# A change to a kernel

A Trainium2 kernel in raw Bass. Each change is traced through the code before it is run; then its result is given, and at the end why.

## The inputs

From the reference program:

~~~python
D_MODEL = 1024
BATCH = 1
SEQ = 256
DEPTH = 1
N_META = 16
POOL_WINDOWS = (2, 4, 8, 16)
N_POOL_GROUPS = 4
POOL_WIDTH = D_MODEL
POOL_GROUP_DIM = POOL_WIDTH // N_POOL_GROUPS
DN_HEADS = 8
DN_HEAD_DIM = 128
DN_WIDTH = DN_HEADS * DN_HEAD_DIM
CONV_WIDTH = 4
CHUNK = 64
N_EXPERT_GROUPS = 4
EXPERTS_PER_GROUP = 8
N_EXPERTS = N_EXPERT_GROUPS * EXPERTS_PER_GROUP
TOP_K_IN_GROUP = 2
D_FF_EXPERT = 512
NORM_EPS = 1e-6
PROJ_SPLITS = [POOL_WIDTH, POOL_WIDTH + 3 * DN_WIDTH, POOL_WIDTH + 4 * DN_WIDTH,
               POOL_WIDTH + 4 * DN_WIDTH + DN_HEADS, POOL_WIDTH + 4 * DN_WIDTH + 2 * DN_HEADS,
               POOL_WIDTH + 4 * DN_WIDTH + 2 * DN_HEADS + D_MODEL]
PROJ_COLS = POOL_WIDTH + 4 * DN_WIDTH + 2 * DN_HEADS + 2 * D_MODEL
kernel_name = "hybrid_pool_gdn_hiermoe_block"
~~~

The reference program's inputs, by name, type and shape:

~~~text
x: float32 [1, 256, 1024]
meta_tokens: float32 [16, 1024]
norm_mix_w: float32 [1, 1024]
w_in: float32 [1, 1024, 7184]
conv_w: float32 [1, 4, 3072]
pool_w: float32 [1, 4, 256, 256]
pool_scale: float32 [1, 1024]
a_log: float32 [1, 8]
dt_bias: float32 [1, 8]
dn_norm_w: float32 [1, 128]
w_out: float32 [1, 1024, 1024]
norm_ffn_w: float32 [1, 1024]
router_group_w: float32 [1, 1024, 4]
router_group_b: float32 [1, 4]
router_expert_w: float32 [1, 1024, 32]
router_expert_b: float32 [1, 32]
expert_w_gate: float32 [1, 4, 8, 1024, 512]
expert_w_up: float32 [1, 4, 8, 1024, 512]
expert_w_down: float32 [1, 4, 8, 512, 1024]
norm_final_w: float32 [1024]
~~~

## The kernel

This version passes the check below. Parts that the changes do not touch are left out, as marked.

~~~python
from contextlib import ExitStack
import numpy as np
import concourse.bass as bass
from concourse import mybir
F32 = mybir.dt.float32
F32R = mybir.dt.float32r
I32 = mybir.dt.int32
U32 = mybir.dt.uint32
ALU = mybir.AluOpType
ACT = mybir.ActivationFunctionType
AX = mybir.AxisListType
P = 128
D = 1024
KT = D // P
META = 16
SEQ = 256
TT = SEQ // P
# ... lines 18 to 31 left out
EXPERTS = GROUPS * PER_GROUP
FF = 512
# ... lines 34 to 39 left out
CHUNK = 4096
SLOTS = 64
# ... lines 42 to 44 left out
RINGS = 3
PAIRS = EXPERTS // 2
QUADS = EXPERTS // 4
PARTS = 4
ROOMS = 2
WIDE = 4 * SLOTS
LOOK = EXPERTS - 8
EARLY = [(1, 0), (1, 1), (1, 2)]
RING_AT = [0, 1, 8, 2, 6, 7, 3, 4, 5]
# ... lines 54 to 62 stand in the diff
ROW_CONV, ROW_MIX, ROW_POOL, ROW_DN, ROWS = 0, 96, 104, 112, 113
FIRST_PIECE = 13
PIECE_STEP = 3
# ... lines 66 to 71 left out
POOL_PARTS = 4
# ... lines 73 to 90 left out
def plan():
    ops, order_of = {}, []
    def op(key, eng, took, deps, due, gets=None, frees=(), table=None, land=0.0):
# ... lines 94 to 269 left out
    def give(key):
# ... lines 271 to 337 left out
SEQ_OF, WHERE, USES, _, _, _ = plan()
# ... lines 339 to 347 left out
def build_block(nc, x, meta_tokens, norm_mix_w, w_in, conv_w, pool_w, pool_scale, a_log, dt_bias, dn_norm_w,
# ... lines 349 to 351 left out
    with ctx:
# ... lines 353 to 363 left out
        S = Named()
        with nc.sbuf_tensor("ring", [P, 9, CHUNK], F32) as ring:
# ... lines 366 to 372 left out
        def take(n, rows=P):
# ... lines 374 to 376 left out
        def take_hall(n, rows=P):
# ... lines 378 to 394 left out
        def chunks(n, rows=CH):
# ... lines 396 to 408 left out
        def aliased(name, shape, dt=F32):
            with nc.sbuf_tensor(name, shape, dt) as t:
# ... lines 411 to 420 left out
        give = sb("give", [P, TT * P], F32R)
        give2 = sb("give2", [P, TT * P], F32R)
        gives = (give, give2)
        desk_at = [0]
        def lay(shape, rows=P):
# ... lines 426 to 444 left out
        spare = sb("spare", [P, CHUNK // 2])
        poolw = spare[:, 0:D].rearrange("p (g a c) -> p g a c", g=2, a=2)
        merged = aliased("merged", [P, KT, SEQ])
        ysb = aliased("ysb", [P, D])
        ylo = sb("ylo", [P, D], F32R)
        yhi = sb("yhi", [P, D], F32R)
        x0 = aliased("x0", [P, TT, D])
        xhi = sb("xhi", [P, TT, D], F32R)
        mhi = xhi[:].rearrange("p i d -> p (i d)")
# ... lines 454 to 460 stand in the diff
        eps = sb("eps", [P, 1])
        prm = take_hall(P)
        prmT = sb("prmT", [P, ROWS])
# ... lines 464 to 476 left out
        def plane(i, rows=CH, n=24):
            return small[0:rows, i, 0:n]
        def plane3(i, rows=CH):
            return (norms[0:rows, i - 32, :] if i >= 32 else small[0:rows, i, 0:24]).rearrange("p (c h) -> p c h", c=NC_)
        X_, AX_, E_, LN_, RL_, SP_, G_, EB_, BETA_, NBETA_, GAM_, EGAM_, CD_, KD_, GL_, SKB_ = range(16)
        MS_, RS_, OSS_, ORS_ = 16, 17, 18, 20
        RKK_, RK_, NB2_, SK2_, QE_ = 32, 33, 34, 35, 36
        banks = ctx.enter_context(nc.psum_tensor("banks", [P, 8, 512], F32))
        pb = [banks[:, i, :] for i in range(8)]
# ... lines 486 to 489 left out
        def lay_bench(shape):
            n = int(np.prod(shape))
            desk_at[0] += n
            assert desk_at[0] <= bench.shape[1], desk_at[0]
            v = bench[:, desk_at[0] - n:desk_at[0]]
            names = "abcd"[:len(shape)]
            return v if len(shape) == 1 else v.rearrange(f"p ({' '.join(names)}) -> p {' '.join(names)}", **dict(zip(names[1:], shape[1:])))
        Gd = spare[0:CH, D:D + LP].rearrange("p (c t) -> p c t", c=NC_)
        xgT = lay_bench([ROOMS, KT, WIDE])
# ... lines 499 to 509 stand in the diff
            return 4 + n % 3
        routw = spare[:, 0:KT * 36].rearrange("p (k n) -> p k n", k=KT)
        rbias = sb("rbias", [P, 36])
        before, every = give[:, 0:P], give[:, P:2 * P]
        ticks = sb("ticks", [P, TT, EXPERTS], F32R)[:]
        rs = sb("rs", [P, TT, 24])
        ru = sb("ru", [P, TT, 16], U32)
        iota_e = sb("iota_e", [P, EXPERTS])
# ... lines 518 to 524 stand in the diff
        gate_v = expert_w_gate[0].rearrange("g e (p k) f -> (g e) p (k f)", p=P)
        up_v = expert_w_up[0].rearrange("g e (p k) f -> (g e) p (k f)", p=P)
        down_v = expert_w_down[0].rearrange("g e (p j) d -> (g e) p (j d)", p=P)
        def filled(eng, key):
            b, n = WHERE[key]
            eng.wait_ge(full[b], n + 1)
            return pb[b]
        def taken(eng, key):
            b, n = WHERE[key]
            eng.wait_ge(free[b], n + 1)
# ... lines 535 to 547 left out
        def low_made(eng, n):
            name, count = LO_AT[n]
            eng.wait_ge(S(name), count)
# ... lines 551 to 557 left out
        def spread(mask, n=CH):
            return mask.rearrange("p (o t) -> p o t", o=1).to_broadcast([CH, NC_, n])
# ... lines 560 to 570 stand in the diff
            eng.wait_ge(S("most"), 1)
            return eng.value_load(mosti[0:1, 0:1], min_val=0, max_val=SEQ)
        def overflow(eng, count, one_pass, rest):
            with eng.If(count <= SLOTS):
                rest(False)
            with eng.Else():
                with eng.Fori(1, PASSES) as ps:
# ... lines 578 to 581 left out
        def _(sp):
# ... lines 583 to 607 left out
            for step in SEQ_OF["sp"]:
                if step[0] == "land" and WIN_SLOTS <= step[1] < len(TILES):
                    n = step[1]
                    load_tile(n)
                    if n in PIECE_AT:
                        c, part = PIECE_AT[n]
                        rows = slice(32 * part, 32 * part + 32)
                        sp.dma_start(ring[rows, RING_AT[c], :], (gate_v, up_v, down_v)[c][0][rows]).then_inc(S(f"first_land{c}"), 16)
# ... lines 616 to 636 left out
            def one_pass(ps):
                base = EXPERTS * ps
                again = not isinstance(ps, int)
                def load(e, c):
                    if e >= RINGS:
                        sp.wait_ge(S(("gu", "gu", "y")[c]), base + (e - RINGS + 1))
                    elif again:
                        sp.wait_ge(S(("gu", "gu", "y")[c]), base)
# ... lines 645 to 651 stand in the diff
                            load(e, c)
# ... lines 653 to 664 stand in the diff
                with sp.Fori(1, PASSES) as ps:
                    one_pass(ps)
# ... lines 667 to 672 left out
        def _(act):
            for i in range(TT):
                act.dma_start(x0[64:128, i, :], x[0, i * P + 64:(i + 1) * P, :]).then_inc(S(f"x_land{i}"), 16)
            def warm(f, n):
                act.wait_ge(S("consts"), CONSTS["eps"])
                nc.scalar.activation(small[:, MS_, 8 + n:9 + n], eps[:], f).then_inc(S("warm"), 1)
            warm(ACT.Sqrt, 0)
            junk = merged[:].rearrange("p k t -> p (k t)")[:, 0:D]
            for n, i in enumerate((2, 0, 1)):
# ... lines 682 to 688 left out
                nc.scalar.activation(small[0:rows, MS_, 4 + i:5 + i], small[0:rows, MS_, i:i + 1], ACT.Sqrt, bias=eps[0:rows]).then_inc(S("rms"), 1)
            def round_tile(n):
# ... lines 691 to 695 left out
                nc.scalar.activation(whi[:, n % HI_SLOTS], win[:, n % WIN_SLOTS].rearrange("p k c -> p (k c)"), ACT.Copy).then_inc(S("whi"), 1)
            def take_tile(n, t, j):
                p = filled(act, ("proj", n))
                if t in "kqv":
# ... lines 700 to 704 left out
                    nc.scalar.activation(acc[:, i, FROM[t]:L], p[:, 0:L - FROM[t]], ACT.Copy, scale=w3).then_inc(S("tap3"), 1)
# ... lines 706 to 724 left out
            for step in SEQ_OF["act"]:
                kind = step[0]
                if kind == "uhi":
# ... lines 728 to 731 left out
                    nc.scalar.activation(uhi[:, k, :], pb[k][:, 0:L], ACT.Copy, scale=prmT[:, ROW_MIX + k:ROW_MIX + k + 1]).then_inc(S("uhi"), 1)
# ... lines 733 to 735 left out
                if kind == "abT":
                    p = filled(act, ("abp",))
                    act.wait_ge(S("consts"), CONSTS["abz"])
                    takes(nc.scalar.activation(abT[:, PAD:LP], p[0:16, 0:L], ACT.Copy), ("abp",))
                if kind == "axp":
                    act.wait_ge(S("xa"), 1)
                    nc.scalar.activation(plane(AX_), plane(X_), ACT.Abs).then_inc(S("a_chain"), 1)
                    act.wait_ge(S("a_chain"), 1)
                    nc.scalar.activation(plane(E_), plane(AX_), ACT.Exp, scale=-1.0).then_inc(S("a_chain"), 1)
                    p = filled(act, ("abt",))
# ... lines 746 to 752 stand in the diff
                    nc.scalar.activation(plane(KD_), plane(GL_), ACT.Exp).then_inc(S("egam"), 1)
                    p = filled(act, ("gamp",))
                    takes(nc.scalar.activation(plane(CD_, P), p[:, 32:56], ACT.Exp), ("gamp",))
# ... lines 756 to 759 left out
                if kind == "mixhi":
                    k = step[1]
                    act.wait_ge(S("mixed"), k + 1)
                    nc.scalar.activation(mhi[:, k * SEQ:(k + 1) * SEQ], merged[:, k, :], ACT.Copy).then_inc(S("mixhi"), 1)
# ... lines 764 to 769 left out
                if kind == "silu":
# ... lines 771 to 777 left out
                    nc.scalar.activation(kqv[:, h % KQV, i, PAD + FROM[t]:LP], acc[:, i, FROM[t]:L], ACT.Silu).then_inc(S("silu"), 1)
# ... lines 779 to 784 left out
                if kind == "rk":
                    h = step[1]
                    act.wait_ge(S("rkk"), h + 1)
                    nc.scalar.activation(plane3(RK_)[:, :, h:h + 1], plane3(RKK_)[:, :, h:h + 1], ACT.Sqrt).then_inc(S("rk"), 1)
                if kind == "ac":
# ... lines 790 to 794 left out
                    for r in range(3):
                        rows = slice(32 * r, 32 * r + 32)
                        nc.scalar.activation(Ac[rows, h % 2], Ab[rows, h % 2, :, rows], ACT.Copy).then_inc(S("ac"), 1)
# ... lines 798 to 832 left out
                        nc.scalar.activation(o1s[:, 0, :], osb[:, c, :], ACT.Square, scale=float(P) ** -0.5,
                                             accum_out=small[0:CH, OSS_, c:c + 1]).then_inc(S("oss"), 1)
# ... lines 835 to 841 stand in the diff
            warm(ACT.Sqrt, 2)
            act.wait_ge(S("gain_land"), 16)
            def cast(n):
                k, i = n % KT, n // KT
                act.wait_ge(S("turned"), KT + n + 1)
                nc.scalar.activation(x2T[:, k, i * P:(i + 1) * P], pb[turn_bank(n)][:, 0:P], ACT.Copy, scale=gain[:, k:k + 1]).then_inc(S("uT"), 1)
# ... lines 848 to 852 left out
            def root_mean(i):
                act.wait_ge(S("ms"), 3 + i + 1)
                nc.scalar.activation(rs[:, i, 22:23], rs[:, i, 0:1], ACT.Sqrt, bias=eps[:]).then_inc(S("rms"), 1)
# ... lines 856 to 865 left out
            for i in range(TT):
                act.wait_ge(S("rinv"), i + 1)
                nc.scalar.activation(xhi[:, i, :], xn[:, i, :], ACT.Copy, scale=rs[:, i, 1:2]).then_inc(S("xhi"), 1)
            act.wait_ge(S("logits"), TT)
            nc.scalar.activation(kept[:, D:2 * D], xres[:, 1, :], ACT.Copy).then_inc(S("kept"), 1)
# ... lines 871 to 877 left out
            for i in range(TT):
                act.wait_ge(S("rexp_in"), i + 1)
                nc.scalar.activation(rs[:, i, 8:12], rt[:, i, 1, 0:GROUPS], ACT.Exp, bias=rs[:, i, 2:3],
                                     accum_out=rs[:, i, 3:4]).then_inc(S("rexp"), 1)
                nc.scalar.activation(rs[:, i, 4:5], rs[:, i, 5:6], ACT.Exp).then_inc(S("rexp"), 1)
            def one_pass(ps):
                base = EXPERTS * ps
                again = not isinstance(ps, int)
# ... lines 886 to 929 stand in the diff
                    n = 2 * i + half
                    act.wait_ge(S("experts_done") if over else S("closed"), 1 if over else n + 1)
                    if n:
                        act.wait_ge(S("ms_last"), n)
                    nc.scalar.activation(junk3, pb[n][:], ACT.Square, scale=1.0 / 32.0, accum_out=rs[:, i, 12 + half:13 + half]).then_inc(S("ms_last"), 1)
                def root(i):
                    act.wait_ge(S("ms_sum"), i + 1)
                    nc.scalar.activation(rs[:, i, 15:16], rs[:, i, 14:15], ACT.Sqrt, bias=eps[:]).then_inc(S("rms_last"), 1)
# ... lines 938 to 945 left out
                nc.scalar.activation(xn[:, 1, 0:512], xn[:, 1, 0:512], ACT.Copy, scale=rs[:, 1, 21:22]).then_inc(S("final_side"), 1)
# ... lines 947 to 952 left out
        def _(pool):
# ... lines 954 to 962 left out
            pool.sem_inc(S("consts"), 1)
# ... lines 964 to 987 left out
            def low_tile(n):
                pool.wait_ge(S("whi"), n + 1)
                w = win[:, n % WIN_SLOTS].rearrange("p k c -> p (k c)")
                for part in range(POOL_PARTS):
                    cols = slice(part * D // POOL_PARTS, (part + 1) * D // POOL_PARTS)
# ... lines 993 to 1080 left out
        def _(dve):
# ... lines 1082 to 1088 left out
            for n, i in enumerate((2, 0, 1)):
# ... lines 1090 to 1093 left out
                for half in range(2):
                    cols = slice(half * 512, half * 512 + 512)
# ... lines 1096 to 1109 left out
            for step in SEQ_OF["dve"]:
# ... lines 1111 to 1116 left out
                if kind == "xa":
                    p = filled(dve, ("abt",))
                    dve.wait_ge(S("bias_land"), 2 * 16)
                    V.tensor_tensor(plane3(X_), p[0:CH, 0:48].rearrange("p (c n) -> p c n", c=3)[:, :, 0:8], bc8[:, 1:2, :].to_broadcast([CH, 3, 8]),
                                    ALU.add).then_inc(S("xa"), 1)
                    dve.wait_ge(S("xa"), 1)
                if kind == "beta":
                    taken(dve, ("abt",))
                    chain(V.tensor_scalar(plane(BETA_), plane(EB_), 1.0, None, ALU.add))
                    chain(V.reciprocal(plane(BETA_), plane(BETA_)))
# ... lines 1127 to 1133 stand in the diff
                if kind == "kdarg":
                    p = filled(dve, ("gamp",))
                    chain(V.tensor_copy(plane(GAM_), p[0:CH, 0:24]))
                    V.tensor_tensor(plane(GL_), p[0:CH, 32:56], plane(GAM_), ALU.subtract).then_inc(S("kdarg"), 1)
# ... lines 1138 to 1142 left out
                if kind == "taps":
# ... lines 1144 to 1150 left out
                    for tap in (2, 1, 0):
# ... lines 1152 to 1157 left out
                        else:
                            ins.then_inc(S("conv"), 1)
                            dve.wait_ge(S("conv"), 3 * j + i + 1)
                            dve.sem_inc(free[WHERE[("proj", n)][0]], 1)
                if kind == "zg":
# ... lines 1163 to 1165 left out
                    V.scalar_tensor_tensor(zs[:, j % 2, :], thB[:, :], 1.0, zs[:, j % 2, :], ALU.add, ALU.mult).then_inc(S("zg"), 1)
                if kind == "norm":
                    h = step[1]
                    p = filled(dve, ("nn", h))
                    def cols(i):
                        return plane3(i)[:, :, h:h + 1]
                    takes(V.tensor_scalar(sums[:, NC_:2 * NC_], p[0:CH, 0:NC_], EPS, None, ALU.add), ("nn", h))
                    g = filled(dve, ("G", h))
                    chain(V.tensor_tensor(Gd, c3(g[0:CH, 0:LP]), ident[0:CH, 0:CH].rearrange("p (o t) -> p o t", o=1).to_broadcast([CH, NC_, CH]), ALU.mult))
                    chain(V.tensor_reduce(sums[:, 0:NC_], Gd, AX.X, ALU.add))
                    chain(V.tensor_scalar(sums[:, 0:NC_], sums[:, 0:NC_], EPS, None, ALU.add))
                    taken(dve, ("nn", h))
# ... lines 1178 to 1186 stand in the diff
                    if h:
                        dve.wait_ge(S("darg"), 2 * h)
                    takes(V.tensor_tensor(rel[:], c3(p[0:CH, 0:LP]), per_token(GAM_, h, CH), ALU.subtract), ("gam", h))
# ... lines 1190 to 1201 left out
                if kind == "base":
# ... lines 1203 to 1209 left out
                    chain(V.tensor_tensor(Tc[:, h % 2], Tmp[:, 0], unit.rearrange("p (o t) -> p o t", o=1).to_broadcast([CH, NC_, 32]), ALU.add))
                    V.transpose(out=Uc[:, h % 2], in_=Tc[:, h % 2]).then_inc(S("base"), 1)
                if kind == "kb":
# ... lines 1213 to 1219 stand in the diff
                    h = step[1]
                    dve.wait_ge(S("kb"), h + 1)
                    if h == 0:
# ... lines 1223 to 1227 left out
                    takes(V.tensor_tensor(Kd[:, h % 3], c3(p[0:CH, 0:NC_ * P]), per_token(KD_, h, P), ALU.mult), ("KT", h))
# ... lines 1229 to 1366 left out
                V.tensor_tensor(plan[:, :, i], pb[4 + 2 * i][:, 64 * i:64 * i + EXPERTS], ticks[:, i, :].bitcast(F32), ALU.mult).then_inc(S("plan"), 1)
# ... lines 1368 to 1398 left out
            def one_pass(ps):
                again = not isinstance(ps, int)
                experts, pairs, parts = EXPERTS * ps, PAIRS * ps, QUADS * PARTS * ps
                def slots_of(q):
                    dve.wait_ge(S("gathered"), parts + q * PARTS)
# ... lines 1404 to 1408 left out
                def bring(q, part):
                    n = q * PARTS + part
                    dve.wait_ge(S("gathered"), parts + (n + 1))
                    if part == 0 and (again or q >= ROOMS):
                        dve.wait_ge(S("gu"), experts + (4 * q - 4))
                    per = KT // PARTS
                    gains = gain[:, per * part:per * (part + 1)].rearrange("p (k o) -> p k o", o=1)
                    V.tensor_tensor(xgT[:, q % ROOMS, per * part:per * (part + 1), :],
                                    pb[FIRST_BANK[part] if q == 0 and not again else 4][:].rearrange("p (k s) -> p k s", k=per),
                                    gains.to_broadcast([P, per, WIDE]), ALU.mult).then_inc(S("xgT"), 1)
                def lower(i):
                    for half in range(2):
                        cols = slice(half * 512, (half + 1) * 512)
# ... lines 1422 to 1427 stand in the diff
                    dve.wait_ge(S("fewer"), TT * ps)
                if again:
                    slots_of(0)
                    for part in range(PARTS):
# ... lines 1432 to 1440 left out
                for e in range(EXPERTS):
                    q, j, i, g = e // 4, e % 4, e // 2, e % 2
                    if g == 0 and i >= 2:
# ... lines 1444 to 1479 stand in the diff
                    cols = slice(half * 512, (half + 1) * 512)
                    dve.wait_ge(S("ms_last"), 2 * i + half + 1)
                    V.tensor_tensor(xn[:, i, cols], pb[2 * i + half][:], wfin[:, cols], ALU.mult).then_inc(S("gained"), 1)
                def total(i):
                    dve.wait_ge(S("ms_last"), 2 * i + 2)
                    V.tensor_tensor(rs[:, i, 14:15], rs[:, i, 12:13], rs[:, i, 13:14], ALU.add).then_inc(S("ms_sum"), 1)
# ... lines 1486 to 1506 left out
        def _(pe):
# ... lines 1508 to 1511 left out
            pe.wait_ge(S("consts"), CONSTS["ident"])
# ... lines 1513 to 1529 left out
            def parts(o, hi, lo, k, lo_at):
# ... lines 1531 to 1726 left out
            def logit(n):
# ... lines 1728 to 1730 left out
                ins = T.matmul(pb[7][:, 0:36], x2T[:, k, i * P:(i + 1) * P], routw[:, k, :], start=(k == 0), stop=(k == KT - 1),
                               skip_group_check=True)
# ... lines 1733 to 1765 left out
            def one_pass(ps):
                again = not isinstance(ps, int)
                experts, pairs, parts = EXPERTS * ps, PAIRS * ps, QUADS * PARTS * ps
                def gather(q, part, k):
                    n = q * PARTS + part
                    per = KT // PARTS
                    if k == 0:
                        pe.wait_ge(S("hot"), QUADS * ps + q + 2)
                        pe.wait_ge(S("xgT"), parts + n - 2)
# ... lines 1775 to 1782 left out
                def gather_first():
# ... lines 1784 to 1801 left out
                    for t in range(TT):
                        products(xhi, PARTS - 1, t)
                    for t in range(TT):
                        pe.wait_ge(S("xlo"), TT + t + 1)
# ... lines 1806 to 1817 stand in the diff
                    if not first:
# ... lines 1819 to 1834 stand in the diff
                    ins.then_inc(S("gu"), 1)
                def spread(i):
                    pe.wait_ge(S("give"), pairs + (i + 1))
                    for half in range(2):
                        pe.wait_ge(S("ylo"), 2 * (PAIRS - 1) * ps + (2 * i + half + 1))
                        for t in range(TT):
                            for y in (yhi, ylo):
# ... lines 1842 to 1871 stand in the diff
                def down(e):
                    pe.wait_ge(S("hT"), experts + (e + 1))
                    if e == 0 and not again:
# ... lines 1875 to 1888 stand in the diff
                    q, j = e // 4, e % 4
                    if q + 1 < QUADS:
                        for k in range(KT // PARTS):
                            gather(q + 1, j, k)
                if again:
                    for part in range(PARTS):
                        for k in range(KT // PARTS):
# ... lines 1896 to 1908 stand in the diff
                        if not again:
                            for n in SEEDS_AT.get(e, ()):
# ... lines 1911 to 1926 stand in the diff
                if over:
                    pe.sem_inc(S("experts_done"), 1)
# ... lines 1929 to 1953 left out
~~~

## The check

Each version is built for the chip and then run in the instruction-level simulator with its race detector on. The run must end, and the outputs must be finite and agree with the reference within bounds. A version can fail by a data race, a semaphore race, a deadlock, NaN or inf, wrong values, a read of memory that it has not written, or a refusal by the build. The simulator fills memory that was never written with NaN and refuses most reads of bytes that still belong to an earlier tile.

## Change 1, to the kernel above

~~~diff
--- before.py
+++ after.py
@@ -54,9 +54,11 @@
 CAST_ACT = [0, 1, 2, 3, 4, 10, 11, 12, 13, 14, 15]
 SEEDS_AT = {0: [2], 1: [3]}
 FIRST_BANK = [5, 4, 7, 6]
-YS = 2 * EXPERTS - 1
+YS = 2 * EXPERTS - 2
+GIVES = PAIRS + 1
 LAG = 2
-SHORT = (EXPERTS - 1) % RINGS
+HTS = LAG + 2
+PIECES = {(EXPERTS - 1, 1): 4, (EXPERTS - 1, 2): 4, (EXPERTS - 2, 2): 2}
 WARM = 16
 BRIDGE = 4
 KQV = 4
@@ -454,7 +456,8 @@
         def mixed_low(k):
             return (ylo, yhi)[k // 4][:, k % 4 * SEQ:(k % 4 + 1) * SEQ]
         wfin = spare[:, 0:D]
-        ylast = ring[:, RING_AT[3 * ((EXPERTS - 2) % RINGS)], 0:D]
+        closing_ring = ring[:, RING_AT[3 * ((EXPERTS - 2) % RINGS)], 0:D]
+        ylasts = closing_ring[:, 0:512], closing_ring[:, 512:D]
         gain = sb("gain", [P, KT])
         ident = sb("ident", [P, P])
         ones = sb("ones", [P, P])
@@ -499,11 +502,13 @@
         rt = bench[:, KT * WIDE:KT * WIDE + TT * 18 * 32].rearrange("p (a b c) -> p a b c", a=TT, b=18)
         xres = bench[:, 0:TT * D].rearrange("p (i d) -> p i d", i=TT)
         junk2 = bench[:, KT * WIDE + TT * 18 * 32:KT * WIDE + TT * 18 * 32 + D]
-        hmid = lay_bench([FF])[0:SLOTS]
+        hmid_all = lay_bench([FF])
+        hmid = hmid_all[0:SLOTS]
         hotw = lay_bench([TT, 2, SLOTS])
         plan = lay_bench([EXPERTS, 2 * TT])
         wslot = lay_bench([2])
-        hT = spare[:, D:D + (LAG + 1) * 4 * SLOTS].rearrange("p (n j s) -> p n j s", n=LAG + 1, j=4)
+        hmid_last = hmid_all[:, 0:FF // 2].rearrange("p (j c) -> p j c", j=2)
+        hT = spare[:, D:D + HTS * 4 * SLOTS].rearrange("p (n j s) -> p n j s", n=HTS, j=4)
         x2T = merged
         kept = merged[:].rearrange("p k t -> p (k t)")
         def turn_bank(n):
@@ -518,7 +523,7 @@
         iota_g = sb("iota_g", [P, EXPERTS])
         iota_c = sb("iota_c", [P, SLOTS])
         below = sb("below", [P, P])
-        share = xgT[:, 0, 0, :]
+        shares = xgT[:, 0, 0, :], xgT[:, 0, 1, :]
         most = sb("most", [P, 8])
         mosti = sb("mosti", [P, 1], I32)
         w_in_v = w_in[0].rearrange("(k p) n -> p k n", p=P)
@@ -560,11 +565,11 @@
         def load_chunk(eng, e, c):
             dst = ring[:, RING_AT[3 * (e % RINGS) + c], :]
             src = (gate_v, up_v, down_v)[c][e]
-            if e == EXPERTS - 1 and c:
-                parts, name = ((2, "last_up_land"), (4, "last_down_land"))[c - 1]
+            if (e, c) in PIECES:
+                parts = PIECES[e, c]
                 dst2, src2 = (v.rearrange("p (s m) -> p s m", s=parts) for v in (dst, src))
                 for n in range(parts):
-                    eng.dma_start(dst2[:, n, :], src2[:, n, :]).then_inc(S(f"{name}{n}"), 16)
+                    eng.dma_start(dst2[:, n, :], src2[:, n, :]).then_inc(S(f"piece_land{e}_{c}_{n}"), 16)
             else:
                 eng.dma_start(dst, src).then_inc(S(f"w_land{3 * (e % RINGS) + c}"), 16)
         def fullest(eng):
@@ -645,7 +650,7 @@
                     load_chunk(sp, e, c)
                 if again:
                     sp.wait_ge(S("closed"), 4 * ps)
-                    sp.sem_inc(S("reload"), 1)
+                    sp.sem_inc(S("pass_begun"), 1)
                 for e in range(RINGS):
                     for c in range(3):
                         if again or (e and (e, c) not in EARLY):
@@ -653,12 +658,16 @@
                 if not again:
                     sp.wait_ge(S("logits"), TT)
                     sp.dma_start(wfin, norm_final_w[None, :].to_broadcast([P, D])).then_inc(S("wf_land"), 16)
-                for e in range(RINGS, EXPERTS + LAG):
-                    if e < EXPERTS:
-                        load(e, 0)
-                        load(e, 1)
+                for e in range(RINGS, EXPERTS - 1):
+                    load(e, 0)
+                    load(e, 1)
                     if e - LAG >= RINGS:
                         load(e - LAG, 2)
+                load(EXPERTS - 3, 2)
+                load(EXPERTS - 1, 0)
+                load(EXPERTS - 1, 1)
+                load(EXPERTS - 2, 2)
+                load(EXPERTS - 1, 2)
             one_pass(0)
             count = fullest(sp)
             with sp.If(count > SLOTS):
@@ -746,7 +755,7 @@
                     takes(nc.scalar.activation(plane3(EB_), p[0:CH, 0:48].rearrange("p (c n) -> p c n", c=3)[:, :, 8:16], ACT.Exp, scale=-1.0), ("abt",))
                 if kind == "aln":
                     act.wait_ge(S("a_chain"), 2)
-                    nc.scalar.activation(plane(LN_), plane(E_), ACT.Ln, bias=1.0).then_inc(S("lnp"), 1)
+                    nc.scalar.activation(plane(LN_), plane(E_), ACT.Ln, bias=1.0).then_inc(S("a_chain"), 1)
                 if kind == "egam":
                     act.wait_ge(S("kdarg"), 1)
                     nc.scalar.activation(plane(EGAM_), plane(GAM_), ACT.Exp).then_inc(S("egam"), 1)
@@ -835,7 +844,7 @@
                 if kind == "ort":
                     h = step[1]
                     act.wait_ge(S("oss"), 3 * h + 3)
-                    act.wait_ge(S("qe"), h + 1)
+                    act.wait_ge(S("qe"), 2 * h + 2)
                     for c in range(NC_):
                         nc.scalar.activation(small[0:CH, ORS_, 4 + c:5 + c], small[0:CH, OSS_, c:c + 1], ACT.Sqrt,
                                              bias=norms[:, QE_ - 32, c * 8 + h:c * 8 + h + 1]).then_inc(S("orms"), 1)
@@ -886,44 +895,51 @@
                 def bring_y(e):
                     n = e + base
                     pair, g = e // 2, e % 2
-                    last = e == EXPERTS - 1
                     act.wait_ge(S("y"), n + 1)
-                    if g == 0 and e < EXPERTS - 2 and (again or pair):
+                    if g == 0 and (again or pair):
                         act.wait_ge(S("given"), 2 * (pair + (PAIRS - 1) * ps))
-                    if e == EXPERTS - 2 and again:
-                        act.wait_ge(S("closed"), 4 * ps)
-                    to = ysb if e < EXPERTS - 2 else ylast
-                    for half in range(1 if last else 2):
-                        nc.scalar.activation(to[g * SLOTS:(g + 1) * SLOTS, half * 512:(half + 1) * 512],
-                                             pb[4 if last else 7][half * 64:half * 64 + SLOTS, :], ACT.Copy).then_inc(S("ysb"), 1)
-                    if g == 1 and not last:
+                    for half in range(2):
+                        nc.scalar.activation(ysb[g * SLOTS:(g + 1) * SLOTS, half * 512:(half + 1) * 512],
+                                             pb[7][half * 64:half * 64 + SLOTS, :], ACT.Copy).then_inc(S("ysb"), 1)
+                    if g == 1:
                         act.wait_ge(S("ysb"), YS * ps + 2 * e + 2)
-                        act.wait_ge(S("give"), PAIRS * ps + (pair + 1))
+                        act.wait_ge(S("give"), GIVES * ps + (pair + 1))
                         for half in range(2):
                             nc.scalar.activation(yhi[:, half * 512:(half + 1) * 512], ysb[:, half * 512:(half + 1) * 512],
                                                  ACT.Copy, scale=wslot[:, pair % 2:pair % 2 + 1]).then_inc(S("yhi"), 1)
+                def bring_last(g):
+                    act.wait_ge(S("y"), base + EXPERTS - 1 + g)
+                    if again and g == 0:
+                        act.wait_ge(S("closed"), 4 * ps)
+                    nc.scalar.activation(ylasts[g], pb[7 - 2 * g][:], ACT.Copy).then_inc(S("ysb"), 1)
                 for e in range(EXPERTS):
                     n = e + base
                     first = e == 0 and not again
                     act.wait_ge(S("gu"), n + 1)
                     if not first:
                         act.wait_ge(S("hTp"), n)
-                    nc.scalar.activation(hmid.rearrange("s (j p) -> s p j", j=4), pb[5][SLOTS:2 * SLOTS].rearrange("s (p j) -> s p j", j=4),
-                                         ACT.Silu).then_inc(S("sgate"), 1)
+                    if e < EXPERTS - 1:
+                        nc.scalar.activation(hmid.rearrange("s (j p) -> s p j", j=4), pb[5][SLOTS:2 * SLOTS].rearrange("s (p j) -> s p j", j=4),
+                                             ACT.Silu).then_inc(S("sgate"), 1)
+                    else:
+                        nc.scalar.activation(hmid_last.rearrange("s j p -> s p j"), pb[5][:, 0:FF // 2].rearrange("s (p j) -> s p j", j=2),
+                                             ACT.Silu).then_inc(S("sgate"), 1)
+                    if e == EXPERTS - 1 and not again:
+                        warm(ACT.Sqrt, 3)
                     act.wait_ge(S("hTp"), n + 1)
-                    if e >= LAG + 1:
-                        act.wait_ge(S("y"), n - LAG)
+                    if e >= HTS:
+                        act.wait_ge(S("y"), n - HTS + 1)
                     elif again:
                         act.wait_ge(S("y"), base)
-                    nc.scalar.activation(hT[:, e % (LAG + 1)], pb[6][:, 0:4 * SLOTS].rearrange("p (j s) -> p j s", j=4), ACT.Copy).then_inc(S("hT"), 1)
-                    if e >= LAG:
+                    nc.scalar.activation(hT[:, e % HTS], pb[6][:, 0:4 * SLOTS].rearrange("p (j s) -> p j s", j=4), ACT.Copy).then_inc(S("hT"), 1)
+                    if LAG <= e < EXPERTS - 1:
                         bring_y(e - LAG)
+                    if e == EXPERTS - 2:
+                        bring_y(EXPERTS - 3)
                     if e == LOOK and not again:
                         counted.append(fullest(act))
-                if not again:
-                    warm(ACT.Sqrt, 3)
-                for e in range(EXPERTS - LAG, EXPERTS):
-                    bring_y(e)
+                for g in range(2):
+                    bring_last(g)
             def finish(over):
                 junk3 = bench[:, ROOMS * KT * WIDE:ROOMS * KT * WIDE + 512]
                 def square(i, half):
@@ -1127,7 +1143,7 @@
                     chain(V.tensor_scalar(plane(NBETA_), plane(BETA_), -1.0, None, ALU.mult))
                 if kind == "g":
                     chain(V.tensor_scalar(plane(RL_), plane(X_), 0.0, None, ALU.max))
-                    dve.wait_ge(S("lnp"), 1)
+                    dve.wait_ge(S("a_chain"), 3)
                     chain(V.tensor_tensor(plane(SP_), plane(RL_), plane(LN_), ALU.add))
                     dve.wait_ge(S("ea"), 1)
                     V.scalar_tensor_tensor(plane3(G_), plane3(SP_), -1.0, bc8[:, 2:3, :].to_broadcast([CH, 3, 8]), ALU.mult, ALU.mult).then_inc(S("g"), 1)
@@ -1178,9 +1194,9 @@
                     V.reciprocal(cols(RKK_), sums[:, 0:NC_].rearrange("p (c o) -> p c o", o=1)).then_inc(S("rkk"), 1)
                     dve.wait_ge(S("rkk"), h + 1)
                     V.tensor_tensor(cols(NB2_), cols(NBETA_), cols(RKK_), ALU.mult).then_inc(S("nb2"), 1)
-                    V.tensor_tensor(cols(SK2_), cols(SKB_), cols(RKK_), ALU.mult).then_inc(S("sk2"), 1)
+                    V.tensor_tensor(cols(SK2_), cols(SKB_), cols(RKK_), ALU.mult).then_inc(S("qe"), 1)
                     V.tensor_scalar(cols(QE_), sums[:, NC_:2 * NC_].rearrange("p (c o) -> p c o", o=1), EPS * P, None, ALU.mult).then_inc(S("qe"), 1)
-                    dve.wait_ge(S("qe"), h + 1)
+                    dve.wait_ge(S("qe"), 2 * h + 2)
                 if kind == "rel":
                     h = step[1]
                     p = filled(dve, ("gam", h))
@@ -1213,7 +1229,7 @@
                     h = step[1]
                     if h >= 2:
                         filled(dve, ("wT", h - 2))
-                    dve.wait_ge(S("sk2"), h + 1)
+                    dve.wait_ge(S("qe"), 2 * h + 2)
                     p = filled(dve, ("KT", h))
                     V.tensor_tensor(Kb[:, h % 2], c3(p[0:CH, 0:NC_ * P]), per_token(SK2_, h, P), ALU.mult).then_inc(S("kb"), 1)
                 if kind == "kd":
@@ -1422,6 +1438,13 @@
                         dve.wait_ge(S("yhi"), 2 * (PAIRS - 1) * ps + (2 * i + half + 1))
                         V.scalar_tensor_tensor(ylo[:, cols], ysb[:, cols], wslot[:, i % 2:i % 2 + 1], yhi[:, cols].bitcast(F32),
                                                ALU.mult, ALU.subtract).then_inc(S("ylo"), 1)
+                def weights(a, b, turned_before):
+                    if again or a:
+                        dve.wait_ge(S("givep"), turned_before)
+                    for t in range(TT):
+                        for f, e in enumerate((a, b)):
+                            ins = V.tensor_scalar(hotw[:, t, f, :], iota_c[:], plan[:, e, t:t + 1], plan[:, e, TT + t:TT + t + 1], ALU.is_equal, ALU.mult)
+                    ins.then_inc(S("hotw"), 1)
                 if again:
                     for i in range(TT):
                         V.tensor_scalar(plan[:, :, i], plan[:, :, i], -float(SLOTS), None, ALU.add).then_inc(S("fewer"), 1)
@@ -1444,36 +1467,37 @@
                         lower(i - 2)
                     if j == 0 and q + 1 < QUADS and (again or q):
                         slots_of(q + 1)
+                    alone = e >= EXPERTS - 2
+                    if e == EXPERTS - 1:
+                        weights(e, e, GIVES * ps + PAIRS)
+                        lower(PAIRS - 2)
+                        dve.wait_ge(S("up_last"), 1 * ps + 1)
                     dve.wait_ge(S("sgate"), experts + (e + 1))
-                    V.tensor_tensor(hmid.rearrange("s (j p) -> s p j", j=4), pb[5][0:SLOTS].rearrange("s (p j) -> s p j", j=4),
-                                    hmid.rearrange("s (j p) -> s p j", j=4), ALU.mult).then_inc(S("hmid"), 1)
+                    if e < EXPERTS - 1:
+                        V.tensor_tensor(hmid.rearrange("s (j p) -> s p j", j=4), pb[5][0:SLOTS].rearrange("s (p j) -> s p j", j=4),
+                                        hmid.rearrange("s (j p) -> s p j", j=4), ALU.mult).then_inc(S("hmid"), 1)
+                    else:
+                        V.tensor_tensor(hmid_last.rearrange("s j p -> s p j"), pb[4][:, 0:FF // 2].rearrange("s (p j) -> s p j", j=2),
+                                        hmid_last.rearrange("s j p -> s p j"), ALU.mult).then_inc(S("hmid"), 1)
                     if g == 0:
-                        if again or i:
-                            dve.wait_ge(S("givep"), pairs + i)
-                        for t in range(TT):
-                            for f in range(2):
-                                ins = V.tensor_scalar(hotw[:, t, f, :], iota_c[:], plan[:, e + f, t:t + 1], plan[:, e + f, TT + t:TT + t + 1], ALU.is_equal, ALU.mult)
-                        ins.then_inc(S("hotw"), 1)
+                        weights(e, e if alone else e + 1, GIVES * ps + i)
                     if q + 1 < QUADS:
                         bring(q + 1, j)
-                    if g == 1:
-                        dve.wait_ge(S("givep"), pairs + (i + 1))
-                        if i < PAIRS - 1:
-                            if i >= 2:
-                                dve.wait_ge(S("given"), 2 * (PAIRS - 1) * ps + 2 * (i - 1))
-                            elif again:
-                                dve.wait_ge(S("given"), 2 * (PAIRS - 1) * ps)
-                                dve.wait_ge(S("yhi"), 2 * (PAIRS - 1) * ps)
-                            V.tensor_reduce(wslot[:, i % 2:i % 2 + 1], pb[6][:, FF // 2:FF // 2 + TT * P], AX.X, ALU.add).then_inc(S("wslot"), 1)
-                            V.tensor_scalar(gives[i % 2][:], pb[6][:, FF // 2:FF // 2 + TT * P], 0.0, None, ALU.is_gt).then_inc(S("give"), 1)
-                            dve.wait_ge(S("wslot"), (PAIRS - 1) * ps + (i + 1))
-                        else:
-                            V.tensor_copy(share, pb[6][:, FF // 2:FF // 2 + TT * P]).then_inc(S("give"), 1)
+                    if alone:
+                        dve.wait_ge(S("givep"), GIVES * ps + PAIRS + g)
+                        V.tensor_copy(shares[g], pb[6][:, FF // 2:FF // 2 + TT * P]).then_inc(S("give"), 1)
+                    elif g == 1:
+                        dve.wait_ge(S("givep"), GIVES * ps + (i + 1))
+                        if i >= 2:
+                            dve.wait_ge(S("given"), 2 * (PAIRS - 1) * ps + 2 * (i - 1))
+                        elif again:
+                            dve.wait_ge(S("given"), 2 * (PAIRS - 1) * ps)
+                            dve.wait_ge(S("yhi"), 2 * (PAIRS - 1) * ps)
+                        V.tensor_reduce(wslot[:, i % 2:i % 2 + 1], pb[6][:, FF // 2:FF // 2 + TT * P], AX.X, ALU.add).then_inc(S("wslot"), 1)
+                        V.tensor_scalar(gives[i % 2][:], pb[6][:, FF // 2:FF // 2 + TT * P], 0.0, None, ALU.is_gt).then_inc(S("give"), 1)
+                        dve.wait_ge(S("wslot"), (PAIRS - 1) * ps + (i + 1))
                     if e == LOOK and not again:
                         counted.append(fullest(dve))
-                lower(PAIRS - 2)
-                dve.wait_ge(S("y"), experts + EXPERTS)
-                V.tensor_copy(ylast[SLOTS:2 * SLOTS, 512:1024], pb[4][SLOTS:2 * SLOTS, :]).then_inc(S("ysb_side"), 1)
             def finish(over):
                 dve.wait_ge(S("wf_land"), 16)
                 def gained(i, half):
@@ -1806,12 +1830,14 @@
                         ins = products(xlo, PARTS - 1, t)
                     ins.then_inc(S("gathered"), 1)
                 def landed(e, c):
-                    short = c and e % RINGS == SHORT
                     if e == 0 and not again:
                         pe.wait_ge(S(f"first_land{c}"), 4 * 16)
                         return
+                    short = sum(k == c and n % RINGS == e % RINGS for n, k in PIECES)
                     loads = ps * (uses(EXPERTS, e % RINGS, RINGS) - short) - (e % RINGS == 0)
                     pe.wait_ge(S(f"w_land{3 * (e % RINGS) + c}"), 16 * (loads + (e // RINGS + 1)))
+                def piece(e, c, n):
+                    pe.wait_ge(S(f"piece_land{e}_{c}_{n}"), 16 * ps + 16)
                 def gate_up(e):
                     q, j = e // 4, e % 4
                     first = e == 0 and not again
@@ -1819,16 +1845,13 @@
                         pe.wait_ge(S("xgT"), parts + PARTS * (q + 1) - 2)
                         pe.wait_ge(S("hmid"), experts + e)
                     landed(e, 0)
-                    if e < EXPERTS - 1:
-                        landed(e, 1)
+                    landed(e, 1)
                     w = [ring[:, RING_AT[3 * (e % RINGS) + c], :].rearrange("p (k f) -> p k f", k=KT) for c in range(2)]
                     for kt in range(KT):
                         if first and kt % 4 == 0:
                             pe.wait_ge(S("xgT_side"), kt // 4 * 2 + 2)
                         if first and kt % 4 == 2:
                             pe.wait_ge(S("xgT"), kt // 4 + 1)
-                        if e == EXPERTS - 1 and kt % (KT // 2) == 0:
-                            pe.wait_ge(S(f"last_up_land{kt // (KT // 2)}"), 16 * ps + 16)
                         for c in range(2):
                             ins = T.matmul(pb[5][(1 - c) * SLOTS:(2 - c) * SLOTS, :], xgT[:, q % ROOMS, kt, j * SLOTS:(j + 1) * SLOTS],
                                            w[c][:, kt, :], start=(kt == 0), stop=(kt == KT - 1), skip_group_check=True)
@@ -1842,30 +1865,50 @@
                                 ins = T.matmul(pb[2 * t + half], gives[i % 2][:, t * P:(t + 1) * P], y[:, half * 512:(half + 1) * 512],
                                                start=False, stop=True, skip_group_check=True)
                         ins.then_inc(S("given"), 1)
-                def spread_last():
-                    pe.wait_ge(S("give"), pairs + PAIRS)
-                    pe.wait_ge(S("ysb"), YS * (ps + 1))
+                def product_last(c):
+                    e = EXPERTS - 1
+                    if c == 0:
+                        pe.wait_ge(S("xgT"), parts + PARTS * (e // 4 + 1) - 2)
+                        pe.wait_ge(S("hmid"), experts + e)
+                        landed(e, 0)
+                    w = ring[:, RING_AT[3 * (e % RINGS) + c], :].rearrange("p (k q h j) -> p k h q j", k=KT, h=2, j=2)
+                    for kt in range(KT):
+                        if c == 1 and kt % (KT // PIECES[e, 1]) == 0:
+                            piece(e, 1, kt // (KT // PIECES[e, 1]))
+                        for half in range(2):
+                            ins = T.matmul(pb[5 - c][half * 64:half * 64 + SLOTS, 0:FF // 2], xgT[:, e // 4 % ROOMS, kt, e % 4 * SLOTS:(e % 4 + 1) * SLOTS],
+                                           w[:, kt, half], start=(kt == 0), stop=(kt == KT - 1), skip_group_check=True)
+                    ins.then_inc(S(("gu", "up_last")[c]), 1)
+                def spread_alone(g):
+                    pe.wait_ge(S("give"), GIVES * ps + PAIRS + g)
+                    pe.wait_ge(S("ysb"), YS * (ps + 1) - 1 + g)
                     for t in range(TT):
                         for half in range(2):
-                            if half == 1:
-                                pe.wait_ge(S("ysb_side"), 1 * ps + 1)
-                            ins = T.matmul(pb[2 * t + half], share[:, t * P:(t + 1) * P], ylast[:, half * 512:(half + 1) * 512],
+                            rows = slice(half * SLOTS, (half + 1) * SLOTS)
+                            ins = T.matmul(pb[2 * t + half], shares[g][rows, t * P:(t + 1) * P], ylasts[g][rows],
                                            start=False, stop=True, skip_group_check=True)
-                            ins.then_inc(S("closed"), 1)
+                            if g:
+                                ins.then_inc(S("closed"), 1)
                 def turn_mid(e):
                     pe.wait_ge(S("hmid"), experts + (e + 1))
                     if again or e:
                         pe.wait_ge(S("hT"), experts + e)
                     if e % 2 == 0 and (again or e):
-                        pe.wait_ge(S("give"), pairs + e // 2)
+                        pe.wait_ge(S("give"), GIVES * ps + e // 2)
+                    if e == EXPERTS - 1:
+                        pe.wait_ge(S("give"), GIVES * ps + PAIRS)
                     if again:
-                        pe.sem_inc(S("turn_over"), 1)
-                    for b in range(4):
-                        ins = T.transpose(pb[6][:, b * SLOTS:(b + 1) * SLOTS], hmid[:, b * P:(b + 1) * P], ident[0:SLOTS, 0:SLOTS])
+                        pe.sem_inc(S("pass_begun"), 1)
+                    if e < EXPERTS - 1:
+                        for b in range(4):
+                            ins = T.transpose(pb[6][:, b * SLOTS:(b + 1) * SLOTS], hmid[:, b * P:(b + 1) * P], ident[0:SLOTS, 0:SLOTS])
+                    else:
+                        for b in range(2):
+                            ins = T.transpose(pb[6][:, 0:4 * SLOTS].rearrange("p (h b s) -> p b h s", h=2, b=2)[:, b], hmid_last[:, b, :], ident[:])
                     ins.then_inc(S("hTp"), 1)
-                def turn_give(i):
-                    pe.wait_ge(S("hotw"), pairs + (i + 1))
-                    pe.wait_ge(S("hT"), experts + (2 * i + 2))
+                def turn_give(n, e):
+                    pe.wait_ge(S("hotw"), GIVES * ps + n)
+                    pe.wait_ge(S("hT"), experts + (e + 1))
                     for t in range(TT):
                         ins = T.transpose(pb[6][:, FF // 2 + t * P:FF // 2 + (t + 1) * P], hotw[:, t].rearrange("p g s -> p (g s)"), ident[:])
                     ins.then_inc(S("givep"), 1)
@@ -1875,14 +1918,15 @@
                         pe.wait_ge(S("most"), 1)
                     if (again or e) and e < EXPERTS - 1:
                         pe.wait_ge(S("ysb"), YS * ps + 2 * e)
-                    if e < EXPERTS - 1:
+                    if (e, 2) not in PIECES:
                         landed(e, 2)
                     w = ring[:, RING_AT[3 * (e % RINGS) + 2], :].rearrange("p (j d) -> p j d", j=4)
                     for j in range(4):
-                        if e == EXPERTS - 1:
-                            pe.wait_ge(S(f"last_down_land{j}"), 16 * ps + 16)
+                        n = PIECES.get((e, 2), 0)
+                        if n and j % (4 // n) == 0:
+                            piece(e, 2, j // (4 // n))
                         for half in range(2):
-                            ins = T.matmul(pb[4 if e == EXPERTS - 1 else 7][half * 64:half * 64 + SLOTS, :], hT[:, e % (LAG + 1), j, :], w[:, j, half * 512:(half + 1) * 512],
+                            ins = T.matmul(pb[5 if e == EXPERTS - 1 else 7][half * 64:half * 64 + SLOTS, :], hT[:, e % HTS, j, :], w[:, j, half * 512:(half + 1) * 512],
                                            start=(j == 0), stop=(j == 3), skip_group_check=True)
                     ins.then_inc(S("y"), 1)
                 def gather_next(e):
@@ -1896,13 +1940,16 @@
                             gather(0, part, k)
                 else:
                     gather_first()
-                for e in range(EXPERTS):
+                for e in range(EXPERTS - 1):
                     i, g = e // 2, e % 2
                     gate_up(e)
-                    if e >= LAG:
+                    if LAG <= e < EXPERTS - 2:
                         down(e - LAG)
                         turn_mid(e)
                         gather_next(e)
+                    elif e == EXPERTS - 2:
+                        turn_mid(e)
+                        down(e - LAG)
                     else:
                         if e == 0 and not again:
                             count_all()
@@ -1911,16 +1958,22 @@
                                 seed(n)
                         gather_next(e)
                         turn_mid(e)
-                    if g:
-                        turn_give(i)
-                    elif i >= 2:
+                    if g or e == EXPERTS - 2:
+                        turn_give(i + 1, e)
+                    if g == 0 and i >= 2:
                         spread(i - 2)
                     if e == LOOK and not again:
                         counted.append(fullest(pe))
+                down(EXPERTS - 3)
+                product_last(0)
+                product_last(1)
+                spread(PAIRS - 2)
+                turn_mid(EXPERTS - 1)
+                turn_give(GIVES, EXPERTS - 1)
                 down(EXPERTS - 2)
+                spread_alone(0)
                 down(EXPERTS - 1)
-                spread(PAIRS - 2)
-                spread_last()
+                spread_alone(1)
                 if again:
                     pe.wait_ge(S("closed"), 4 * ps + 4)
             def finish(over):
~~~

### Trace

1. Hunks in diff order.
- Constants: YS 63 to 62, GIVES = 17, HTS = 4, PIECES for (31,1), (31,2) and (30,2).
- `ylasts`: two 512-column halves of ring slot 0. `hmid_all`/`hmid_last` in bench. `hT` has four slots in `spare`. `shares`: two rows of xgT room 0.
- `load_chunk`: piece semaphores. SP: load order and `pass_begun`.
- ACT: Ln counts on `a_chain`; `ort` waits on `qe`; `bring_y`, `bring_last`, the loop over experts.
- DVE: `a_chain`, `qe`, `weights`, the last two experts handled alone.
- PE: `landed`, `piece`, `gate_up`, `product_last` (banks 5 and 4), `spread_alone`, `turn_mid`, `turn_give`, `down`, tail order.

2. Merged small semaphores. The `axp` step raises `a_chain` twice; `aln` waits for 2 and makes it 3, and DVE waits for 3. `qe` gets two increments per head, from SK2 and QE, and the printed waits ask 2h+2: 2 for head 0, 16 for head 7. Both increments come from DVE. `pass_begun` is raised by SP and PE, with no printed wait that either could satisfy wrongly.

3. Loads. SP loops e = 3..30 with (e,0), (e,1), and (e-2,2) from e = 5, so down chunks 3..28 go out. Then come (29,2), (31,0), (31,1), (30,2), (31,2): none is missing or doubled. (31,1) waits gu >= 29, the end of expert 28, its slot's previous reader. (31,2) waits y >= 29, which `down(28)` supplies.

4. Piece sizes. Up: 4096/4 = 1024 columns = two kt; `product_last` waits piece kt//2 at kt 0, 2, 4, 6. Down 30: two pieces, waited at j = 0 and 2. Down 31: four, one per j. `landed` subtracts `short` per column and residue, which matters only when ps > 0; (31,1) and (31,2) have residue 1, (30,2) residue 0. The `landed` count for (31,0) has short 0, as it is an ordinary load.

5. Is the last gate/up layout consistent? f = 4q + 2h + j by "(k q h j)". Bank 5 row 64h+s, column 2q+j holds gate f; bank 4 holds up the same way. `hmid_last[64h+s, j, q]` takes it. Transposing block b gives partition q, columns (h,s), stored at (2h+b)*64+s, which is hT index 2h+b. `down` pairs index j with FF row 4p+j. The mapping agrees. DVE has one PSUM and one SBUF input, all starting at partition 0. The two output halves occupy different quadrants, so each `start` clears only its own `has_written` bits, as the Trainium skill's PSUM page describes zero regions.

6. Bank 4 and bank 5 reuse. Bank 4 was the gather bank; `product_last(0)` waits xgT >= 30 (pass 0), every bring having finished. Bank 5 waits hmid >= 31, and that DVE product follows sgate 31, covering both readers. `down(31)` overwrites bank 5 after hT >= 32, which ACT issues after its Silu with hTp >= 32 between; that transpose waited for hmid 32.

7. Could `hmid_all` rows 64..127 hold something live? Bench offset is 2*8*256 = 4096, columns to 4608. `junk2` spans 3200..4224 and `junk3` is 4096..4608; the first belongs to the phase before, the second starts only after `closed`. Silu 31 waits hTp >= 31, the transpose of expert 30's hmid.

8. hT slots. At e = 4 the write waits y >= 1 (down 0 read slot 0); at e = 31, y >= 28 (down 27 read slot 3). Extent 1024 + 4*4*64 = 2048 columns, exactly `spare`'s width. Gd, routw and wfin use it earlier or elsewhere; unprinted users of columns 1792..2047 cannot be checked.

9. Give counts. Pairs 0..14 give 15, alone experts two more: 17 = GIVES, and likewise hotw and givep. `weights(30,30)` waits givep >= 15; `weights(31,31)` waits 16; `turn_give(16,30)` and `turn_give(17,31)` wait those hotw counts. Both f slots carry the same expert, so shares rows 0..63 and 64..127 are copies. Half h multiplies its row copy with `ylasts[g]` rows 64h.., which hold output half h: banks 2t and 2t+1. Different row tiles write different banks, so the row-tile collision on that page does not arise.

10. `spread` still waits `pairs + (i + 1)`, 16 per pass although give now has 17. For pass 0 it is exact. For ps = 1 it is one short. Is `gives` then read early? The same function waits ylo for 2i+1 and 2i+2; `lower(i)` runs at DVE step 2i+4, after give i at 2i+1, and its yhi wait requires ACT to have seen GIVES*ps+i+1. That closes it.

11. Bank 6. `turn_mid(30)` waits give >= 15, `turn_mid(31)` give >= 16 and hT >= 31. Each `turn_give` waits hT, so ACT's read of columns 0..255 never meets a PE write or the DVE read of the upper half.

12. ysb: experts 0..29 give 60, `bring_last` two: YS = 62. `down(30)` waits 60, freeing bank 7. `spread_alone` waits 61 and 62. `closed` rises only for g = 1, four times, in bank order 0..3. Ring slot 0 was last read by gate 30; `bring_last` waits y >= 31. Room 0 of xgT was last read by expert 27, before `shares` is written.

13. Deadlock in the tail. PE: turn_mid(30), down(28) (ysb 56, ACT step 29), turn_give(16) (hT 31, hotw 16), spread(13) (ylo 28), down(29) (ysb 58). ACT step 30 does hT 31 before bring_y(28), which needs y 29 and given 28, both earlier on PE than down(29). bring_y(29) then needs y 30. DVE step 31 does weights, lower(14) on yhi 30, then up_last, which needs no DVE work of step 31. No cycle.

14. Between passes, SP reloads after `closed`; `bring(0)` needs `gathered`, issued after PE waits `closed`, so shares are read first. Named semaphores: 12 new (10 pieces, up_last, pass_begun) against 11 removed, net one more; the total is not printed. The 3-D transpose output and 3-D moving operand have matching element counts (128 and 256); the Trainium skill does not say how the builder checks their shapes.

15. Weighing: no printed line fails. The riskiest new access is `down(31)` writing bank 5 and its drain through `bring_last(1)`, closed by hT >= 32 and y >= 32. Remaining doubt lies in unprinted `spare` users, the semaphore total and builder shape checks. The forecast is a pass.

Verdict before the run: it passes the check (chance of passing: 83 in 100).

### Result

The version passed the check. It also gave the right result on a Trainium2 chip.

## Why change 1 passed

A near version deadlocked:

~~~text
DeadlockException: Deadlock detected!
simulate(): machine quiescent with 7 timeline(s) still parked — deadlock:
  Core 0: ACT waits for PE, PE waits for ACT.
  The program has branches, so an instruction said to be still to come may never run.
  Core 0: ACT is stuck at I-2052 (EventSemaphore, just before kernel.py:925): s_gu (Sem145) is 31 and must be >= 32. PE I-10569 (Matmult, kernel.py:1880) would add 1, but comes 25 instructions after I-10542, where PE is stuck; 32 more instructions would add to it.
[cut]
~~~

From that version to this one:

~~~diff
--- before.py
+++ after.py
@@ -925,9 +925,6 @@
                         nc.scalar.activation(hmid_last.rearrange("s j p -> s p j"), pb[5][:, 0:FF // 2].rearrange("s (p j) -> s p j", j=2),
                                              ACT.Silu).then_inc(S("sgate"), 1)
-                    if e == EXPERTS - 1:
-                        bring_y(EXPERTS - 4)
-                        bring_y(EXPERTS - 3)
-                        if not again:
-                            warm(ACT.Sqrt, 3)
+                    if e == EXPERTS - 1 and not again:
+                        warm(ACT.Sqrt, 3)
                     act.wait_ge(S("hTp"), n + 1)
                     if e >= HTS:
@@ -936,6 +933,8 @@
                         act.wait_ge(S("y"), base)
                     nc.scalar.activation(hT[:, e % HTS], pb[6][:, 0:4 * SLOTS].rearrange("p (j s) -> p j s", j=4), ACT.Copy).then_inc(S("hT"), 1)
-                    if LAG <= e < EXPERTS - 2:
+                    if LAG <= e < EXPERTS - 1:
                         bring_y(e - LAG)
+                    if e == EXPERTS - 2:
+                        bring_y(EXPERTS - 3)
                     if e == LOOK and not again:
                         counted.append(fullest(act))
~~~

The riskiest place is the tail, where PE now runs `down(EXPERTS - 3)` before `product_last(0)`. `down(29)` waits `ysb` for 58, which needs `bring_y(28)`. In this version ACT's expert-30 turn does that under `if LAG <= e < EXPERTS - 1: bring_y(e - LAG)`, then `bring_y(EXPERTS - 3)`, all before its wait for `gu` 32. `bring_y(28)` needs y 29 from `down(28)` and given 28 from `spread(13)`, both earlier on PE than `down(29)`, so no cycle forms.

In the near version the bound was `EXPERTS - 2`, and `bring_y(EXPERTS - 4)` stood at expert 31, behind `gu` 32. That increment comes from the last matmul of `product_last(0)`, behind `down(29)` on PE. The message shows ACT parked with `s_gu` at 31, needing 32, and PE I-10569 coming after the stuck I-10542. I-10542 is likely `down(29)`'s wait for `ysb`; the message does not name that semaphore.

The kernel before the change ran `gate_up(31)` before `down(29)` and brought 28 at expert 30, so the wait for `gu` 32 depended on neither. The rule comes from the code: each engine's program here blocks at a wait, so no engine's wait may depend on work placed behind it.

The trace in hindsight. The forecast was right. Step 13 decided it: it placed "ACT step 30 does hT 31 before bring_y(28)", with both its needs ahead of `down(29)` on PE; the near version lacked `bring_y(28)` in ACT step 30. One detail is false: step 10 says `lower(i)` runs at DVE step 2i+4, but `lower(14)` runs at step 31, as step 13 has it. That is still after give 14 at step 29, so the conclusion stands. Step 14's "issued after PE waits `closed`" does not hold for the first repeated pass: the PE wait stands only under `if again:` at a pass's end. The pass settles the doubts over the semaphore total, the shape checks of the 3-D operands and the unprinted users of `spare` for the input run. Whether the overflow passes ran is not shown.

To carry over. When a product is moved ahead of the last expert's gate and up products on PE, check that ACT drains the bank that product needs before ACT's own wait on those later products.
